# A change to a kernel

A Trainium2 kernel in raw Bass. Each change is traced through the code before it is run; then its result is given, and at the end why.

## The inputs

From the reference program:

~~~python
D_MODEL = 1024
BATCH = 1
SEQ = 512
DEPTH = 1
PLE_DIM = 256
D_MIX = D_MODEL
CONV_WIDTH = D_MIX // 2
CONV_HEADS = 8
POOL_WIDTH = D_MIX - CONV_WIDTH
POOL_WINDOWS = (2, 4, 8, 16)
POOL_GROUP = POOL_WIDTH // len(POOL_WINDOWS)
IN_PROJ_WIDTH = 3 * CONV_WIDTH + POOL_WIDTH
CONV_K = 3
PEER_HEADS = 8
PEER_QDIM = 256
PEER_HALF = PEER_QDIM // 2
N_KEYS = 128
N_EXPERTS = N_KEYS * N_KEYS
PEER_TOPK = 16
TOKEN_BLOCK = 128
EPS = 1e-6
DEPTH_2 = 2
CTX_LEN = 256
GRID_W = 64
N_MIXERS = 3
ROPE_BASE = 10000.0
BLOCK = 128
A_HEADS = 16
A_KV_HEADS = 4
A_GROUP = A_HEADS // A_KV_HEADS
A_HEAD_DIM = D_MODEL // A_HEADS
A_WIDTH = A_HEADS * A_HEAD_DIM
A_KV_WIDTH = A_KV_HEADS * A_HEAD_DIM
A_IN = 2 * A_WIDTH + 2 * A_KV_WIDTH
WINDOW = 128
B_HEADS = 16
B_NOPE = 64
B_ROPE = 32
B_V = 64
B_Q_LORA = D_MODEL // 2
B_KV_LORA = D_MODEL // 4
B_WIDTH = B_HEADS * B_V
B_IN = B_Q_LORA + B_KV_LORA + B_ROPE + B_WIDTH
C_INNER = 2 * D_MODEL
C_HEAD_DIM = 64
C_HEADS = C_INNER // C_HEAD_DIM
def setup_inputs(seed=0):
    out = dict(first_inputs(seed))
    for name, value in second_inputs(seed + 1).items():
        if name != "x":
            out[name + "_2"] = value
    return out
def setup_inputs(seed=0):
    import zlib
    import numpy as np
    out = dict(_drawn_inputs(seed))
    spreads = {}
    factors = {'g_ple': 7.696,
     'ctx_2': 3.675,
     'ada_b_2': 7.697,
     'norm_g_2': 8.0,
     'a_sink_2': 8.0,
     'b_q_norm_2': 8.0,
     'b_w_uq_2': 3.58,
     'b_kv_norm_2': 8.0}
    for name, (base, spread) in spreads.items():
        noise = np.random.default_rng([zlib.crc32(name.encode()), seed]).standard_normal(out[name].shape)
        drawn = base * np.exp(spread * noise) if base else spread * noise
        out[name] = __import__('jax').numpy.asarray(drawn.astype(out[name].dtype))
    for name, factor in factors.items():
        out[name] = (out[name] * factor).astype(out[name].dtype)
    return out
~~~

## The kernel

This version passes the check below. Parts that the changes do not touch are left out, as marked.

~~~python
import math
from collections import Counter
import numpy as np
import concourse.bass as bass
from concourse import mybir
from concourse.alu_op_type import AluOpType as ALU
F32 = mybir.dt.float32
F32R = mybir.dt.float32r
U32 = mybir.dt.uint32
AF = mybir.ActivationFunctionType
AX = mybir.AxisListType
P = 128
T = 512
NT = T // P
C = 256
TC = T + C
D = 1024
# ... lines 18 to 31 left out
GROUP = 8
JOB_ROWS = [0, 0, 6, 10, 10, 10, 10, 10]
ROW_LAG = sum(JOB_ROWS) + 6
STAGE = 32
STAGES = N // STAGE
BLOCK = 8
QUAD = 4
# ... lines 39 to 50 left out
    at, out = 0, {}
# ... lines 52 to 62 left out
NORMS = {"mix": (KC, T, 0), "ffn": (KC, T, 4), "ple": (KC, T, 0), "a_ctx": (KC, C, 3), "a_x": (KC, T, 2),
         "final": (KC, T, 3), "b_ctx": (KC, C, 7), "b_x": (KC, T, 6), "b_ckv_x": (2, T, 4), "b_ckv_ctx": (2, C, 3),
# ... lines 65 to 83 left out
    def tick(self, name, key, by=1):
        assert (name, key) not in self.value, (name, key)
        self.count[name] += by
        self.value[name, key] = self.count[name]
        return self.sem(name), by
    def at(self, name, key):
        value = self.known[name, key] if self.known else 1
        return self.sem(name), value
def write(nc, d, known):
    s = Signals(nc, known)
    tick, at = s.tick, s.at
# ... lines 95 to 105 left out
    def rounded(name, first, *shape):
        return nc.alloc_sbuf_tensor_at(name, [P, *shape], F32R, offset=SBUF_AT + first * T * 4)[
            tuple(slice(None) for _ in range(len(shape) + 1))]
# ... lines 109 to 112 left out
    c_both = rounded("ctx_both", 24, KC, 2 * C)
    ch, cl = c_both[:, :, 0:C], c_both[:, :, C:2 * C]
# ... lines 115 to 127 left out
    psum = nc.alloc_psum_tensor("psum", [P, 8 * T], F32)
    bank = [psum[:, b * T:(b + 1) * T] for b in range(8)]
# ... lines 130 to 132 left out
    def K(name, rows=slice(0, P)):
        first, n = CON[name]
        return con[rows, first:first + n]
# ... lines 136 to 163 left out
    hidden = area(10, HID_RING, N)
    weight = area(24, 2 * STAGES, BLOCK * STAGE)
    ada_w = [area(8 + 2 * j, D) for j in range(ADA_RING)]
    cond = area(12, 2, D)
    spent = area(89, D)
    x_rows = area(89, D)
    rows = [area(first, D) for first in (14, 72, 74, 80)]
    choice_f, chosen, row_act, row_w = (columns_at(91 * T + i * P, P) for i in range(4))
    row_acc = area(86, D)
    ada_v = ada[:, :, :, :, :].rearrange("p l s c j -> p (l s c j)")
    ada_b = vec[:, VEC["ada_b"][0]:VEC["ada_b"][0] + 48]
    ple_w, emb = area(76, 2, KC, P), area(82, 2, T)
    sig = [area(46, T), area(47, T)]
    ctx, hc = area(32, KC, C), area(36, KC, C)
    kt = area(40, 2, TC)
    vt = area(43, TC // P, 256)
    v_rows = [area(36, TC), columns_at(36 * T + TC, TC)]
    a_go = area(76, KC, TC)
    tmp = area(90, T)
    qr = [columns_at(8 * T + c * TC, TC) for c in range(5)] + [columns_at(72 * T + c * TC, TC) for c in range(2)] + [
        columns_at(88 * T, TC)]
    prob = [columns_at(first * T, 641) for first in (36, 38, 46, 90)]
    local_t = [[area(48, 4 * 3 * P), area(54, 4 * 3 * P)], [area(25, 4 * 3 * P), area(60, 4 * 3 * P)]]
    far_t = [[area(51, 2, TC), area(57, 2, TC)], [area(28, 2, TC), area(68, 2, TC)]]
    mask_r = rounded("mask_rounded", 24, T)
    SC = [psum[:, 0:2 * T], psum[:, 2 * T:4 * T]]
    PT = psum[:, 4 * T:6 * T]
    A_PT = [bank[4], bank[5]]
    SINK = T + C
    cq, ckv = area(40, 4, T), area(84, 2, TC)
    kh = [area(32, 2, TC), area(35, 2, TC)]
    qh = [area(38, 2, T), area(30, 2, T)]
    wv, vp = area(26, 2, D), area(48, TC // P, D)
    b_go = area(76, KC, T)
    pair_w = [area(72, 1152), area(87, 1152)]
    wq_at = (slice(0, 96), slice(96, 224))
    wq_v = [w[:, 0:896].rearrange("p (k n) -> p k n", n=224) for w in pair_w]
    wk_v = [w[:, 896:1152].rearrange("p (k n) -> p k n", n=128) for w in pair_w]
    b_prob = [columns_at(44 * T, TC), columns_at(44 * T + TC, TC), columns_at(60 * T, TC)]
    b_probt = [[area(first + 3 * half, TC // P, 2 * P) for half in range(2)] for first in (64, 10)]
    rope_rows = (slice(64, 96), slice(32, 64))
    head_rows = (slice(0, 96), slice(0, P))
    xn_a = area(11, 4, T)
    rstd_2 = area(91, T)
    gathered_2 = area(10, T)
    sums = {name: gathered_2 if name in ("final", "b_ctx") else gathered for name in GATHERED}
    inverse = {name: rstd_2 if name in ("a_ctx", "final", "b_ctx", "b_ckv_ctx") else rstd for name in NORMS}
    def square(name, c):
        return squares[SQUARES.index((name, c)) % SQUARE_RING][:, 0:NORMS[name][1]]
    def square_read(name, c):
        if name in GATHERED and c < KC - 1:
            return "gathered", (name, max(c, 1))
        return "norm_sum", (name, c)
    norm_src = {"mix": h, "ffn": h, "ple": h, "final": h, "a_x": h, "b_x": h, "out": h, "a_ctx": ctx, "b_ctx": ctx,
                "b_cq": cq, "b_ckv_x": ckv[:, :, 0:T], "b_ckv_ctx": ckv[:, :, T:TC]}
    norm_dst = norm_src | {"mix": xn, "ffn": xn, "ple": xn, "out": xn, "a_ctx": hc, "b_ctx": hc}
    def normed_at(name, c):
        return xn_a[:, c % 4, :] if name in ("a_x", "b_x") else norm_dst[name][:, c, :]
    def gain_of(name, c):
        of = {"mix": "g_mix", "ffn": "g_ffn", "ple": "g_ple", "final": "g_final", "out": "final_g", "b_cq": "q_norm",
              "b_ckv_x": "kv_norm", "b_ckv_ctx": "kv_norm"}
        if name in of:
            return V(of[name], c)
        if name == "a_x":
            return fin_gain[:, c:c + 1]
        layer, j = "ab".index(name[0]), int(name.endswith("ctx"))
        return ada[:, layer, 1, c, j:j + 1]
    def shift_of(name, c):
        if name in ("mix", "ffn", "ple"):
            return None
        layer, j = "ab".index(name[0]), int(name.endswith("ctx"))
        return ada[:, layer, 0, c, j:j + 1]
    def norm_parts(name):
        return (ch, cl) if name.endswith("ctx") else (xh, xl)
    A_JOBS, B_JOBS = 16 * (TC // P), 16 * NT
    PROBS = 3
    def a_job(j):
        i, rest = divmod(j, 2 * (TC // P))
        return i, rest % 2, rest // 2
    def b_job(j):
# ... lines 244 to 250 stand in the diff
    ADA_AT = {}
    for name, n in [("w_in", n) for n in range(16)] + [("w_o", n) for n in range(8)] + [
            ("w_q", n // 3 * 2 + n % 3 // 2) for n in range(24)]:
        ADA_AT.setdefault(unit(name, n), []).append(len([j for js in ADA_AT.values() for j in js]))
    def taken(n):
        if n < 4:
            return ("up_a", "up_v")[n % 2], n
        if n < 12:
            return ("c_gate", "z")[n % 2], (n - 4) // 2
        return "convolved", n - 12
    ROWS = []
    for n in range(ENTRIES + ROW_LAG):
        ROWS += [("u", n)] * (n < ENTRIES) + [("v", n - ROW_LAG)] * (n >= ROW_LAG)
    ROW_STEPS = [("job", j) for j in range(JOBS)] + [("up", n) for n in range(1, KEYS - UNDER_ROUTER)] + [
        ("down", e) for e in range(KEYS)]
    ROWS_AT = {step: [] for step in ROW_STEPS}
    LAST_ROWS = KEYS - 4
    used = rest = 0
    for step in ROW_STEPS:
        kind, n = step
        if kind == "job":
            more = JOB_ROWS[n]
        elif kind == "up":
            more = 1 + n % 3 // 2 if n < KEYS - UNDER_ROUTER - LAST_UPS else 2
        else:
            rest = rest or len(ROWS) - used
            more = (n + 1) * rest // LAST_ROWS - n * rest // LAST_ROWS if n < LAST_ROWS else 0
        ROWS_AT[step] = list(range(used, used + more))
        used += more
    FETCH_AT = {}
    for j in range(JOBS):
        for k, row in enumerate(ROWS_AT["job", j]):
            n = JOB_UNIT[j] + (k + 1) * (JOB_UNIT[j + 1] - JOB_UNIT[j]) // JOB_ROWS[j] + 1
            FETCH_AT.setdefault(min(n, UNDER_ROUTER), []).append(row)
    GELU_AT = {}
    for at_step, step in enumerate(ROW_STEPS):
        for j in ROWS_AT[step]:
            if ROWS[j][0] == "u" and ROWS[j][1] % GROUP == GROUP - 1:
                GELU_AT.setdefault(ROW_STEPS[at_step + 1], []).append(ROWS[j][1] // GROUP)
    def a_tiles(t):
        if t >= NT:
            return T, [4, 5]
        k0, k1 = max(0, t - 1), min(NT, t + 2)
        return T - (k1 - k0) * P, list(range(k0, k1)) + [4, 5]
    def tensor(PE):
        PE.wait_ge(*at("filled", "eps"))
        def norm_sums(name):
            chunks, width, b = NORMS[name]
            for c in range(chunks):
                PE.wait_ge(*at("squared", (name, c)))
                PE.matmul(bank[b][:, 0:width], ones[:, :], square(name, c), start=c == 0,
                          stop=c == chunks - 1).then_inc(*tick("norm_sum", (name, c)))
        def gathered_sums(name):
            chunks, width, b = NORMS[name]
            PE.wait_ge(*at("gathered", (name, chunks - 2)))
            PE.matmul(bank[b][:, 0:width], ones[:, :], sums[name][:, 0:width], start=True, stop=False)
            PE.wait_ge(*at("squared", (name, chunks - 1)))
            PE.matmul(bank[b][:, 0:width], ones[:, :], square(name, chunks - 1), start=False, stop=True).then_inc(
                *tick("norm_sum", (name, chunks - 1)))
        def chunk(u, b, k, parts, start, stop):
            w = u % 2
            if parts is not None:
                PE.wait_ge(*at("low", (parts, k)))
            PE.matmul(bank[b], wh[w][:, k, :], xh[:, k, :], start=start, stop=False)
            PE.matmul(bank[b], wh[w][:, k, :], xl[:, k, :], start=False, stop=False)
            last = PE.matmul(bank[b], wl[w][:, k, :], xh[:, k, :], start=False, stop=stop)
            if stop:
                last.then_inc(*tick("unit", u))
        def on_x_pair(u, banks, parts):
            PE.wait_ge(*at("weights", u))
            for i in range(KC + LAG):
                if i < KC:
                    chunk(u, banks[0], i, parts, i == 0, i == KC - 1)
                if i == LAG:
                    PE.wait_ge(*at("weights", u + 1))
                if i >= LAG:
                    chunk(u + 1, banks[1], i - LAG, None, i == LAG, i == KC - 1 + LAG)
        def dense(u, b, rh, rl, n, m, parts, ks, done, order=range(KC)):
            out, w = bank[b][0:m, 0:n], u % 2
            for k in order[:ks]:
# ... lines 331 to 346 left out
        def on_context(u, b, m=P, parts=None):
            w = u % 2
            PE.wait_ge(*at("weights", u))
            for k in range(KC):
                if parts is not None:
                    PE.wait_ge(*at("low", (parts, k)))
                if k:
                    PE.matmul(bank[b][0:m, 0:C], wl[w][:, k, 0:m], ch[:, k, :], start=False, stop=False)
                last = PE.matmul(bank[b][0:m, :], wh[w][:, k, 0:m], c_both[:, k, :], start=k == 0, stop=k == KC - 1)
                if k == 0:
                    PE.matmul(bank[b][0:m, 0:C], wl[w][:, k, 0:m], ch[:, k, :], start=False, stop=False)
# ... lines 358 to 394 left out
        for half in range(2):
# ... lines 396 to 399 left out
        def up_unit(i):
            if i >= 4:
                PE.wait_ge(*at("gelued", i - 4))
            elif i == 0:
                PE.wait_ge(*at("rooted", "ffn"))
            elif i >= 2:
                PE.wait_ge(*at("x_rows", i - 2))
            on_rest(unit("up", i), 4 + i % 4)
        def keys_of(job):
            t, heads = job // 2, range(job % 2 * 4, job % 2 * 4 + 4)
            for i in range(2):
# ... lines 411 to 413 left out
                elif job >= 2:
# ... lines 415 to 425 left out
        def scatter(i):
# ... lines 427 to 431 left out
            elif i == 0:
# ... lines 433 to 447 left out
        for e in range(KEYS):
# ... lines 449 to 452 left out
            for n in range(KC):
                if e == 0 and n < 4:
                    PE.wait_ge(*at("staged", QUADS - 4 + n))
                elif e == 0:
# ... lines 457 to 487 left out
        def rope(key, dst, b, rows, rot):
            PE.matmul(bank[b][0:rows, 0:T], rot, dst[0:rows, 0:T], start=True, stop=True).then_inc(
# ... lines 490 to 525 left out
            for t in range(TC // P):
                last = PE.transpose(PT[:, t * P:(t + 1) * P], v_rows[p][:, t * P:(t + 1) * P], K("ident"))
            last.then_inc(*tick("v_turned", p))
        v_turn(0)
        for n in range(KC):
            b = 2 * (n % 4)
            if n >= 4:
                PE.wait_ge(*at("a_silu", n - 4))
                PE.wait_ge(*at("a_gate_ctx", n - 4))
            elif n == 0:
                PE.wait_ge(*at("v_rows", 1))
                PE.wait_ge(*at("v_rows_ctx", 1))
            elif n == 2:
                PE.wait_ge(*at("vt", 1))
            elif n == 3:
                PE.wait_ge(*at("roped", ("k", 1)))
            on_both(unit("a_gate", n), b, b + 1)
            if n == 0:
                v_turn(1)
        def q_rope(i):
            PE.wait_ge(*at("qr", i))
            rope(("q", i), qr[i], 2 * (i % 4), P, K("rot_a"))
        for i in range(8):
            if i < 4:
                PE.wait_ge(*at("a_silu", 4 + i))
                PE.wait_ge(*at("a_gate_ctx", 4 + i))
            else:
                PE.wait_ge(*at("roped", ("q", i - 4)))
            on_both(unit("a_q", i), 2 * (i % 4), 2 * (i % 4) + 1)
            if i:
                q_rope(i - 1)
        q_rope(7)
        def a_scores(j):
            i, _, t = a_job(j)
            p = i % 2
            lo, tiles = a_tiles(t)
            both = [(SC[half], slice(64 * half, 64 * half + 64)) for half in range(2)]
            if j:
                PE.wait_ge(*at("exped", ("a", j - 2)))
                PE.wait_ge(*at("exped", ("a", j - 1)))
            else:
                PE.wait_ge(*at("mask_r", 0))
                for n in range(8):
                    PE.wait_ge(*at("roped", ("q", n)))
            for sc, rows in both:
                last = PE.matmul(sc[:, T:TC], qr[i][rows, t * P:(t + 1) * P], kt[rows, p, T:TC], start=True, stop=True)
            if t < NT:
                first = tiles[0]
                for sc, rows in both:
                    PE.matmul(sc[:, lo:T], qr[i][rows, t * P:(t + 1) * P], kt[rows, p, first * P:(tiles[-3] + 1) * P],
                              start=True, stop=False)
                sides = [0] * (t > 0) + [2] * (t < NT - 1)
                for sc, rows in both:
                    if len(sides) == 2:
                        out = sc[:, lo:T].rearrange("p (n c) -> p n c", c=P)[:, 0:3:2, :]
                        cut = mask_r[:, 0:3 * P].rearrange("p (n c) -> p n c", c=P)[:, 0:3:2, :]
                    elif sides == [2]:
                        out, cut = sc[:, T - P:T], mask_r[:, 2 * P:3 * P]
                    else:
                        out, cut = sc[:, lo:lo + P], mask_r[:, 0:P]
                    last = PE.matmul(out, mask_r[:, 3 * P:4 * P], cut, start=False, stop=True)
            last.then_inc(*tick("scored", ("a", j)))
        def a_turn(j):
            n = len(a_tiles(a_job(j)[2])[1])
            if j:
                PE.wait_ge(*at("prob_t", ("a", j - 2)))
                PE.wait_ge(*at("prob_t", ("a", j - 1)))
            for half in range(2):
                PE.wait_ge(*at("normed", ("a", j + half)))
                for b in range(n):
                    out = A_PT[half][:, b * P:(b + 1) * P] if b < 4 else bank[7][:, half * P:(half + 1) * P]
                    last = PE.transpose(out, prob[(j + half) % 4][:, b * P:(b + 1) * P], K("ident"))
            last.then_inc(*tick("prob_turned", ("a", j)))
        def turn(key, j, probs, n):
            PE.wait_ge(*at("normed", (key, j)))
            if j:
                PE.wait_ge(*at("prob_t", (key, j - 1)))
            for b in range(n):
                last = PE.transpose(PT[:, b * P:(b + 1) * P], probs[j % PROBS][:, b * P:(b + 1) * P], K("ident"))
            last.then_inc(*tick("prob_turned", (key, j)))
# ... lines 606 to 615 stand in the diff
                rows = slice(64 * half, 64 * half + 64)
                local, far = local_t[i % 2][half], far_t[i % 2][half]
                if piece < 2 or piece >= 6:
                    j = piece % 2
                    v = vt[:, 4 + j, kv * 64:(kv + 1) * 64]
                    if piece < 2:
                        last = PE.matmul(bank[6][rows, :], v, far[:, j, 0:T], start=j == 0, stop=False)
                    else:
                        last = PE.matmul(bank[6][rows, 0:C], v, far[:, j, T:TC], start=j == 0, stop=j == 1)
                else:
                    j = piece - 2
                    t0, t1 = max(0, j - 1), min(NT, j + 2)
                    cols = local[:, j * 3 * P + (t0 - j + 1) * P:j * 3 * P + (t1 - j + 1) * P]
                    last = PE.matmul(bank[6][rows, t0 * P:t1 * P], vt[:, j, kv * 64:(kv + 1) * 64], cols, start=False,
                                     stop=j == 3)
            if piece in (5, 7):
                last.then_inc(*tick("weighed", ("a", i, piece // 7)))
        a_scores(0)
        for j in range(0, A_JOBS, 2):
# ... lines 635 to 645 stand in the diff
            if n >= 3:
                PE.wait_ge(*at("a_out", n - 3))
            elif n < 2:
                PE.wait_ge(*at("exped", ("a", A_JOBS - 2 + n)))
            else:
                PE.wait_ge(*at("prob_t", ("a", A_JOBS - 1)))
            on_both(unit("a_out", n), 2 * (n % 3), 2 * (n % 3) + 1, parts=("a_go_x", "a_go_ctx") if n == 0 else (None, None))
        PE.wait_ge(*at("a_out", 3))
        on_context(unit("a_out", 6), 1)
        PE.wait_ge(*at("a_out", 4))
        on_context(unit("a_out", 7), 3)
        for k in range(KC):
            if k == KC // 2:
                gathered_sums("b_ctx")
            chunk(unit("a_out", 6), 0, k, None, k == 0, k == KC - 1)
        for k in range(KC):
            chunk(unit("a_out", 7), 2, k, None, k == 0, k == KC - 1)
        on_context(unit("b_kv"), 1, parts="b_ctx")
        gathered_sums("b_x")
        PE.wait_ge(*at("a_out", 5))
        on_context(unit("b_kv", 1), 5)
        PE.wait_ge(*at("a_out", 7))
        on_x_pair(unit("b_kv"), (0, 4), "b_x")
        on_both(unit("b_kr"), 2, 3, m=96)
        for n in range(4):
            if n >= 2:
                PE.wait_ge(*at("ckv_ctx", n - 2))
            on_x(unit("b_q", n), B_BANKS[n])
            if n == 0:
                PE.wait_ge(*at("kr_x", 1))
                PE.wait_ge(*at("ckv", 1))
                rope(("kr", 0), kh[0][:, 0, :], 0, 96, K("rot_b", slice(0, 96))[:, 0:96])
                norm_sums("b_ckv_x")
            elif n == 1:
                PE.wait_ge(*at("kr_ctx", 1))
                norm_sums("b_ckv_ctx")
        for n in range(KC):
            if n < 4:
                PE.wait_ge(*at("cq", n))
            elif n == 4:
                PE.wait_ge(*at("roped", ("kr", 1)))
            else:
                PE.wait_ge(*at("rooted", ("b_ckv_x", "b_ckv_ctx", "b_cq")[n - 5]))
            on_x(unit("b_gate", n), B_BANKS[n])
            if n == 0:
                norm_sums("b_cq")
        PE.wait_ge(*at("wv_loaded", 0))
        PE.wait_ge(*at("normed", ("b_ckv_ctx", 1)))
        for n in range(2 * (TC // P)):
            t, half = divmod(n, 2)
            if n < 8:
                PE.wait_ge(*at("b_silu", n))
            else:
                PE.wait_ge(*at("vp", n - 8))
            for k in range(2):
                last = PE.matmul(bank[B_BANKS[n % 8]], ckv[:, k, t * P:(t + 1) * P], wv[:, k, half * T:(half + 1) * T],
                                 start=k == 0, stop=k == 1)
            last.then_inc(*tick("v_up", n))
        def project(pair, step):
            w = pair % 2
            if step == 0:
                PE.wait_ge(*at(f"pair{w}_loaded", pair))
                if pair:
                    PE.wait_ge(*at("roped", ("qh", pair - 1, 1)))
                else:
                    PE.wait_ge(*at("vp", 9))
                    PE.wait_ge(*at("normed", ("b_cq", 3)))
                for k in range(2):
                    last = PE.matmul(bank[7], wk_v[w][:, k, :], ckv[:, k, 0:T], start=k == 0, stop=k == 1)
                last.then_inc(*tick("k_up", (pair, 0)))
            elif step == 1:
                PE.wait_ge(*at("k_head", (pair, 0)))
                for k in range(2):
                    last = PE.matmul(bank[7][:, 0:C], wk_v[w][:, k, :], ckv[:, k, T:TC], start=k == 0, stop=k == 1)
                last.then_inc(*tick("k_up", (pair, 1)))
            elif step % 2 == 0:
                i = step // 2 - 1
                if i:
                    PE.wait_ge(*at("roped", ("qh", pair, 0)))
                else:
# ... lines 726 to 735 left out
        def b_scores(j):
# ... lines 737 to 741 left out
            elif j == 0:
# ... lines 743 to 748 left out
        def b_weigh(pair, two, piece):
            if piece == 0:
                PE.wait_ge(*at("prob_t", ("b", 8 * pair + 4 * two + 3)))
                if pair and two == 0:
                    PE.wait_ge(*at("b_gated", pair - 1))
            for half in range(2):
                head = 2 * pair + half
                last = PE.matmul(bank[6][64 * half:64 * half + 64, two * 2 * P:(two + 1) * 2 * P],
                                 vp[:, piece, head * 64:(head + 1) * 64], b_probt[two][half][:, piece, :],
                                 start=piece == 0, stop=piece == 5)
            if piece == 5:
                last.then_inc(*tick("weighed", ("b", pair, two)))
# ... lines 761 to 764 left out
        for j in range(B_JOBS):
# ... lines 766 to 771 left out
            if j >= 4:
                for piece in range(sum(B_PIECES[:j % 4]), sum(B_PIECES[:j % 4 + 1])):
                    b_weigh((j - 4) // 8, (j - 4) // 4 % 2, piece)
        for piece in range(6):
            b_weigh(7, 1, piece)
        for n in range(KC):
# ... lines 778 to 780 left out
            elif n == 0:
                PE.wait_ge(*at("exped", ("b", B_JOBS - 1)))
                PE.wait_ge(*at("prob_t", ("b", B_JOBS - 1)))
            elif n == 3:
# ... lines 785 to 787 left out
    def scalar(ACT):
# ... lines 789 to 796 left out
        def square_chunk(name, c):
# ... lines 798 to 800 left out
            scale = {"a_x": V("g_final", c), "final": EPS ** 0.5}.get(name, 1.0)
# ... lines 802 to 899 left out
        for half in range(2):
# ... lines 901 to 906 left out
        def gelu_rows(step):
            for g in GELU_AT.get(step, []):
                part = row_act[:, g * GROUP:(g + 1) * GROUP]
                ACT.wait_ge(*at("row_used", ROWS.index(("u", (g + 1) * GROUP - 1))))
                ACT.activation(part, part, AF.Gelu_apprx_tanh).then_inc(*tick("row_act", g))
# ... lines 912 to 918 left out
        def stage_gates(i):
            half, where = i // (STAGE // QUAD), i % (STAGE // QUAD)
            if where == 0 and half >= 2:
                ACT.wait_ge(*at(f"g_out{half % 2}", half - 2))
            ACT.wait_ge(*at("scattered", i))
            ACT.activation(stage[half % 2][:, :, where * QUAD:(where + 1) * QUAD],
# ... lines 925 to 937 left out
        for n in range(1, KEYS - UNDER_ROUTER):
# ... lines 939 to 942 left out
            if n in (KEYS - UNDER_ROUTER - 5, KEYS - UNDER_ROUTER - 3):
                for part in (0, 1):
                    ACT.wait_ge(*at(f"g_out{part}", STAGES - 2 + part))
# ... lines 946 to 972 left out
        for n in range(KC):
# ... lines 974 to 984 left out
            elif n == 2:
# ... lines 986 to 988 left out
            elif n == 3:
# ... lines 990 to 1013 left out
        def a_silu_ctx(n):
            go = a_go[:, n, T:TC]
            ACT.wait_ge(*at("a_gate_ctx", n))
            ACT.activation(go, go, AF.Silu).then_inc(*tick("a_silu_ctx", n))
# ... lines 1018 to 1045 left out
        def a_turn(j):
# ... lines 1047 to 1049 left out
            local, far, pt = local_t[i % 2][half], far_t[i % 2][half], A_PT[half]
            if half == 0:
                ACT.wait_ge(*at("prob_turned", ("a", j)))
                if t == 0 and i >= 2:
                    ACT.wait_ge(*at("weighed", ("a", i - 2, 1)))
            if near:
                first = tiles[0] * 2 * P + (t + 1) * P
                where = local[:, first:first + near * 2 * P].rearrange("p (n c) -> p n c", c=2 * P)[:, :, 0:P]
                ACT.activation(where, pt[:, 0:near * P].rearrange("p (n c) -> p n c", c=P), AF.Copy)
            there = far[:, :, t * P:(t + 1) * P]
# ... lines 1060 to 1064 left out
            last.then_inc(*tick("prob_t", ("a", j)))
# ... lines 1066 to 1073 left out
        ACT.wait_ge(*at("a_gated", (7, 1)))
# ... lines 1075 to 1116 left out
        for n in range(4):
# ... lines 1118 to 1125 left out
            elif n == 1:
                root("b_ckv_x")
            elif n == 2:
# ... lines 1129 to 1148 left out
        def project(pair, step):
            k, q = kh[pair % 2], qh[pair % 2]
            if step < 2:
                cols, n = (slice(0, T), T) if step == 0 else (slice(T, TC), C)
# ... lines 1153 to 1157 left out
            elif step % 2 == 0:
# ... lines 1159 to 1164 left out
        def b_turn(j):
            pair, half, t = b_job(j)
            ACT.wait_ge(*at("prob_turned", ("b", j)))
            if half == 0 and t % 2 == 0 and pair:
                ACT.wait_ge(*at("weighed", ("b", pair - 1, t // 2)))
            ACT.activation(b_probt[t // 2][half][:, :, t % 2 * P:(t % 2 + 1) * P],
                           PT[:, 0:TC].rearrange("p (n c) -> p n c", c=P), AF.Copy).then_inc(*tick("prob_t", ("b", j)))
# ... lines 1172 to 1181 left out
        ACT.wait_ge(*at("weighed", ("b", 7, 0)))
# ... lines 1183 to 1195 left out
    def vector(DVE):
# ... lines 1197 to 1208 left out
        def normalise_chunk(name, c):
            DVE.scalar_tensor_tensor(normed_at(name, c), norm_src[name][:, c, :], gain_of(name, c),
                                     inverse[name][:, 0:NORMS[name][1]], ALU.mult, ALU.mult).then_inc(
# ... lines 1212 to 1233 left out
        def modulate(u):
            for j in ADA_AT[u]:
                DVE.wait_ge(*at(f"ada{j % ADA_RING}_in", j))
                for i in range(2):
                    if j and i == 0:
                        DVE.wait_ge(*at("ada_used", (j - 1, 0)))
                    DVE.scalar_tensor_tensor(ada_w[j % ADA_RING] if i else spent, ada_w[j % ADA_RING], 1.0,
                                             cond[:, i, :], ALU.mult, ALU.mult,
# ... lines 1242 to 1247 left out
        for n in range(16):
# ... lines 1249 to 1255 left out
            elif n % 2 and n < 12:
# ... lines 1257 to 1259 left out
                DVE.tensor_tensor(z[:, c, :], bank[n % 4], z[:, c, :], ALU.mult).then_inc(*tick(*taken(n)))
            elif n >= 8 and n % 2 == 0:
# ... lines 1262 to 1264 left out
                step(("conv1", c), DVE.scalar_tensor_tensor(y[:, 1:T], z[:, c, 0:T - 1], V("conv_w", c), y[:, 1:T],
                                                            ALU.mult, ALU.add))
                DVE.scalar_tensor_tensor(y[:, 0:T - 1], z[:, c, 1:T], V("conv_w", 8 + c), y[:, 0:T - 1],
                                         ALU.mult, ALU.add).then_inc(*tick("conv2", c))
            if n >= 12:
# ... lines 1270 to 1272 left out
                DVE.tensor_tensor(mix[:, c, :], bank[n % 4], mix[:, c, :], ALU.mult).then_inc(*tick(*taken(n)))
# ... lines 1274 to 1295 left out
        def finish_gates(job):
            t, cols = job // 2, slice(job % 2 * 64, job % 2 * 64 + 64)
# ... lines 1298 to 1301 left out
            DVE.tensor_tensor(gate[:, t, cols].rearrange("p (n k) -> p n k", k=TOPK), e,
                              tot.rearrange("p (t o) -> p t o", o=1).to_broadcast([P, NT, TOPK]), ALU.mult).then_inc(
                                  *tick("gated", job))
            DVE.wait_ge(*at("gated", job))
        def route(job):
            tile, cols = job // 2, slice(job % 2 * 64, job % 2 * 64 + 64)
# ... lines 1308 to 1363 left out
            for i in range(2):
                place = abf[:, i, :, :].rearrange("p t (k o) -> p (t k) o", o=1).to_broadcast([P, NT * TOPK, TOPK])
                step(("eq", job, i), DVE.tensor_tensor(eq, iota16, place, ALU.is_equal))
                for t in range(NT):
                    e = eq[:, t * TOPK:(t + 1) * TOPK, :]
                    last = DVE.tensor_tensor(
                        e, e, indf[:, i, t, :].rearrange("p (o a) -> p o a", o=1).to_broadcast([P, TOPK, TOPK]), ALU.mult)
# ... lines 1371 to 1374 left out
        def use_row(j):
            table, entry = ROWS[j]
            one = rows[j % ROW_RING]
            DVE.wait_ge(*at(f"row{j % ROW_RING}_in", j))
            if table == "u":
                if entry == 0:
                    DVE.wait_ge(*at("x_rows", 1))
                DVE.scalar_tensor_tensor(one, one, 1.0, x_rows, ALU.mult, ALU.mult,
                                         accum_out=row_act[:, entry:entry + 1]).then_inc(*tick("row_used", j))
                return
            group = slice(entry, entry + GROUP)
            if entry % GROUP == 0:
# ... lines 1387 to 1389 left out
                DVE.tensor_tensor(row_w[:, group], row_act[:, group], gate[:, 0, group], ALU.mult).then_inc(
# ... lines 1391 to 1393 left out
            if entry == 0:
                DVE.tensor_scalar(row_acc, one, weight_of, None, ALU.mult).then_inc(*tick("row_used", j))
            else:
                DVE.wait_ge(*at("row_used", ROWS.index(("v", entry - 1))))
                DVE.scalar_tensor_tensor(row_acc, one, weight_of, row_acc, ALU.mult, ALU.add).then_inc(
                    *tick("row_used", j))
        for job in range(JOBS):
            route(job)
            if job == 1:
                step("choice", DVE.scalar_tensor_tensor(choice_f, idx[0][:, 0, :], float(KEYS), idx[1][:, 0, :],
                                                        ALU.mult, ALU.add))
# ... lines 1405 to 1407 left out
        def one_hots(i):
# ... lines 1409 to 1416 left out
            for j in range(QUAD):
                t = first + j
                last = DVE.tensor_scalar(hot0[:, b * QUAD + j, :], iota, entry[0][:, t:t + 1], entry[2][:, t:t + 1],
                                         ALU.is_equal, ALU.mult)
# ... lines 1421 to 1428 left out
        def weigh_hidden(e):
# ... lines 1430 to 1434 left out
            DVE.tensor_tensor(one, one, gates, ALU.mult).then_inc(*tick("weighted", e))
# ... lines 1436 to 1455 left out
        step("biased", DVE.tensor_tensor(biased, biased, ada_b.rearrange("p (a o) -> p a o", o=1).to_broadcast([P, 48, 2]),
                                         ALU.add))
        ng = vec[:, VEC["norm_g"][0]:VEC["norm_g"][0] + 16].rearrange("p (l c) -> p l c", c=KC)
        for j in range(2):
            for layer in range(2):
                gain = ada[:, layer, 1, :, j]
                DVE.scalar_tensor_tensor(gain, gain, 1.0, ng[:, layer, :], ALU.add, ALU.mult).then_inc(
                    *tick("gains", (j, layer)))
        DVE.wait_ge(*at("gains", (0, 0)))
        first = VEC["g_final"][0]
        step("fin_gain", DVE.tensor_tensor(fin_gain[:, :], ada[:, 0, 1, :, 0], vec[:, first:first + KC], ALU.mult))
        sinks = vec[:, VEC["sink"][0]:VEC["sink"][0] + 16]
        DVE.wait_ge(*at("peer_added", 7))
        low_weights(unit("ple", 1))
        norm("ple")
        for n in range(KC):
            if n:
                low_weights(unit("ple", n) + 1)
            DVE.wait_ge(*at("sigmoid", n))
            DVE.wait_ge(*at("embedded", n))
            DVE.tensor_tensor(sig[n % 2], sig[n % 2], bank[4 + n % 4], ALU.mult).then_inc(*tick("ple_gated", n))
            DVE.wait_ge(*at("ple_gated", n))
            DVE.tensor_tensor(h[:, n, :], h[:, n, :], sig[n % 2], ALU.add).then_inc(*tick("ple_added", n))
            if n == 2:
                norm("a_ctx")
        DVE.wait_ge(*at("ple_added", 7))
        low_weights(unit("a_k", 1))
        norm("a_x")
        def rope(key, dst, b, rows, cos, sin, rotated=None):
            DVE.wait_ge(*at("rotated", rotated or key))
            DVE.tensor_tensor(tmp[rows, 0:T], bank[b][rows, 0:T], sin, ALU.mult).then_inc(*tick("rope_sin", key))
            step(("rope_cos", key), DVE.tensor_tensor(dst[rows, 0:T], dst[rows, 0:T], cos, ALU.mult))
            DVE.tensor_tensor(dst[rows, 0:T], dst[rows, 0:T], tmp[rows, 0:T], ALU.add).then_inc(*tick("roped", key))
            DVE.wait_ge(*at("roped", key))
        def context_sum(u, b, dst, rows=slice(0, P)):
            DVE.wait_ge(*at("unit_ctx", u))
            return DVE.tensor_reduce(dst, bank[b][rows, :].rearrange("p (a c) -> p c a", a=2), AX.X, ALU.add)
        def a_rope(key, dst, b):
            rope(key, dst, b, slice(0, P), K("cos_a"), K("sin_a"))
        for p in range(2):
            context_sum(unit("a_k", p), (0, 4)[p], kt[:, p, T:TC]).then_inc(*tick("kt_ctx", p))
        low_weights(unit("a_v", 0))
        a_rope(("k", 0), kt[:, 0, :], 6)
        low_weights(unit("a_v", 1))
        context_sum(unit("a_v", 0), 7, v_rows[0][:, T:TC]).then_inc(*tick("v_rows_ctx", 0))
        a_rope(("k", 1), kt[:, 1, :], 6)
        low_weights(unit("a_gate"))
        context_sum(unit("a_v", 1), 3, v_rows[1][:, T:TC]).then_inc(*tick("v_rows_ctx", 1))
        invert("final")
        for n in range(KC):
            u = unit("a_gate", n)
            low_weights(u + 1)
            normalise_chunk("final", n)
            context_sum(u, 2 * (n % 4) + 1, a_go[:, n, T:TC]).then_inc(*tick("a_gate_ctx", n))
        for i in range(8):
            u = unit("a_q", i)
            low_weights(u + 1)
            if i:
                a_rope(("q", i - 1), qr[i - 1], 2 * ((i - 1) % 4))
            context_sum(u, 2 * (i % 4) + 1, qr[i][:, T:TC]).then_inc(*tick("qr_ctx_sum", i))
            DVE.wait_ge(*at("qr_ctx_sum", i))
            DVE.tensor_scalar(qr[i][:, T:TC], qr[i][:, T:TC], A_SCALE, None, ALU.mult).then_inc(*tick("qr_ctx", i))
        a_rope(("q", 7), qr[7], 6)
        DVE.wait_ge(*at("a_silu_ctx", 7))
        def maxima(key, j, lo, hi, sink=None, scored=None):
            sc, sm = SC[j % 2], small[:, j % 16, :]
            DVE.wait_ge(*at("scored", (key, j if scored is None else scored)))
            if sink is not None:
                step(("sunk", j), DVE.tensor_copy(sc[:, SINK:SINK + 1], sinks[:, sink:sink + 1]))
            DVE.tensor_reduce(sm[:, 1:2], sc[:, lo:hi], AX.X, ALU.max, negate=True).then_inc(*tick("maxed", (key, j)))
        def normalise(key, j, probs, n):
            pr, sm = probs[j % len(probs)], small[:, j % 16, :]
            DVE.wait_ge(*at("exped", (key, j)))
            step(("inverse", key, j), DVE.reciprocal(sm[:, 3:4], sm[:, 2:3]))
            DVE.tensor_scalar(pr[:, 0:n], pr[:, 0:n], sm[:, 3:4], None, ALU.mult).then_inc(*tick("normed", (key, j)))
        def a_maxima(j):
            i, half, t = a_job(j)
            maxima("a", j, a_tiles(t)[0], SINK + 1, (i // 2) * 4 + 2 * (i % 2) + half if t == 0 else None,
                   j // 2 * 2)
        def a_normalise(j):
            normalise("a", j, prob, TC - a_tiles(a_job(j)[2])[0])
        def a_gates(i, part):
            chunk = (i % 2) * 4 + i // 2
            where, n = (slice(0, T), T) if part == 0 else (slice(T, TC), C)
            go = a_go[:, chunk, where]
            DVE.wait_ge(*at("weighed", ("a", i, part)))
            DVE.tensor_tensor(go, bank[6][:, 0:n], go, ALU.mult).then_inc(*tick("a_gated", (i, part)))
        a_maxima(0)
        a_maxima(1)
        for j in range(0, A_JOBS, 2):
# ... lines 1546 to 1559 stand in the diff
        for k in range(KC):
            low_part("a_go_ctx", k, a_go[:, k, T:TC], ch[:, k, :], cl[:, k, :])
        for k in range(KC):
            low_part("a_go_x", k, a_go[:, k, 0:T], xh[:, k, :], xl[:, k, :])
        def context_out(n, b):
            gain = ada[:, 0, 2, n, 1:2]
            DVE.wait_ge(*at("unit_ctx", unit("a_out", n)))
            step(("a_ctx_out", n), DVE.scalar_tensor_tensor(ctx[:, n, :], bank[b][:, 0:C], gain, ctx[:, n, :],
                                                            ALU.mult, ALU.add))
            DVE.scalar_tensor_tensor(ctx[:, n, :], bank[b][:, C:2 * C], gain, ctx[:, n, :],
                                     ALU.mult, ALU.add).then_inc(*tick("a_ctx_out", n))
        def x_out(n, b):
            DVE.wait_ge(*at("unit", unit("a_out", n)))
            DVE.scalar_tensor_tensor(h[:, n, :], bank[b], ada[:, 0, 2, n, 0:1], h[:, n, :], ALU.mult, ALU.add).then_inc(
                *tick("a_out", n))
        for n in range(6):
            low_weights(unit("a_out", n) + 1)
            context_out(n, 2 * (n % 3) + 1)
            x_out(n, 2 * (n % 3))
        low_weights(unit("a_out", 7))
        context_out(6, 1)
        context_out(7, 3)
        DVE.wait_ge(*at("a_ctx_out", 7))
        norm("b_ctx")
        x_out(6, 0)
        low_weights(unit("b_kv"))
        x_out(7, 2)
        low_weights(unit("b_kv", 1))
        DVE.wait_ge(*at("a_out", 7))
        norm("b_x")
        for n in range(2):
            context_sum(unit("b_kv", n), (1, 5)[n], ckv[:, n, T:TC]).then_inc(*tick("ckv_ctx", n))
        low_weights(unit("b_kr"))
        u = unit("b_kr")
        low_weights(u + 1)
        for i in range(2):
            context_sum(u, 3, kh[0][0:96, i, T:TC], slice(0, 96)).then_inc(*tick("kr_ctx", i))
        low_weights(unit("b_q", 1))
        DVE.wait_ge(*at("kr_ctx", 1))
        DVE.wait_ge(*at("kr_x", 1))
        for i in range(2):
            rope(("kr", i), kh[0][:, i, :], 0, rope_rows[i], K("cos_b", rope_rows[i]), K("sin_b", rope_rows[i]), ("kr", 0))
        DVE.tensor_copy(kh[1][64:96, 0, :], kh[0][64:96, 0, :])
        DVE.tensor_copy(kh[1][0:64, 1, :], kh[0][0:64, 1, :]).then_inc(*tick("kr_twice", 1))
        low_weights(unit("b_q", 2))
        norm("b_ckv_x")
        low_weights(unit("b_q", 3))
        norm("b_ckv_ctx")
        low_weights(unit("b_gate"))
        for n in range(KC - 1):
            low_weights(unit("b_gate", n) + 1)
            if n == 1:
                norm("b_cq")
        def b_maxima(j):
            maxima("b", j, 0, TC)
        def b_normalise(j):
            normalise("b", j, b_prob, TC)
        def b_rope(pair, i):
            rope(("qh", pair, i), qh[pair % 2][:, i, :], 7, rope_rows[i], K("cos_b", rope_rows[i]),
                 K("sin_b", rope_rows[i]))
        def b_gates(pair):
            gx = b_go[:, pair, 0:T]
            DVE.wait_ge(*at("weighed", ("b", pair, 1)))
            DVE.tensor_tensor(gx, bank[6], gx, ALU.mult).then_inc(*tick("b_gated", pair))
        b_rope(0, 0)
        b_rope(0, 1)
        b_maxima(0)
        b_maxima(1)
        b_normalise(0)
        for j in range(B_JOBS):
            pair, half, t = b_job(j)
            if pair and half == 0 and t == 2:
                b_gates(pair - 1)
            if j + 1 < B_JOBS:
                b_normalise(j + 1)
            if pair < 7 and j % 8 in (3, 5):
                b_rope(pair + 1, (j % 8 - 3) // 2)
            if j + 2 < B_JOBS:
                b_maxima(j + 2)
        b_gates(7)
# ... lines 1640 to 1643 left out
        for n in range(KC):
# ... lines 1645 to 1647 left out
            DVE.scalar_tensor_tensor(h[:, n, :], bank[b], ada[:, 1, 2, n, 0:1], h[:, n, :], ALU.mult, ALU.add).then_inc(
# ... lines 1649 to 1651 left out
    def gpsimd(POOL):
# ... lines 1653 to 1670 left out
        for g, w in enumerate(POOL_WINDOWS):
# ... lines 1672 to 1681 left out
            POOL.tensor_tensor(pooled[:, g, :], src[:, lo:lo + T], inv_count[:, g, :], ALU.mult).then_inc(
# ... lines 1683 to 1688 left out
        def fetch_row(j):
# ... lines 1690 to 1694 left out
            POOL.indirect_dma_start(rows[j % ROW_RING], None, d[f"{table}_rows"], bass.IndirectOffsetOnAxis(
                ap=chosen[:, entry:entry + 1].bitcast(U32), axis=0)).then_inc(*tick(f"row{j % ROW_RING}_in", j, 16))
        for i in range(UNDER_ROUTER + 1):
# ... lines 1698 to 1705 left out
            for row in FETCH_AT.get(i, []):
# ... lines 1707 to 1720 left out
    def sync(SP):
        def load_unit(u):
# ... lines 1723 to 1728 left out
            elif u < N_UNITS:
# ... lines 1730 to 1769 left out
        for n in range(1, KEYS - UNDER_ROUTER):
            store_hidden(UNDER_ROUTER + n)
            for part in range(STAGES):
                last = (part + 1) * (STAGE // QUAD) - 1
                if quads_before(n - 1) <= last < quads_before(n):
                    SP.wait_ge(*at("staged", last))
                    load(f"g_out{part % 2}", part, d["G"][part, :, :, :], stage[part % 2])
            if n == KEYS - UNDER_ROUTER - LAST_UPS + 2:
                for part in (0, 1):
                    SP.wait_ge(*at(f"g_out{part}", STAGES - 2 + part))
# ... lines 1780 to 1815 left out
def rope_tables(dim):
    rows = T // 64
    t = np.arange(rows * 64)
# ... lines 1819 to 1827 left out
    for half in range(2):
# ... lines 1829 to 1832 left out
def constants():
    out = np.zeros((P, N_CON), np.float32)
    def put(name, value, row=0):
        at = CON[name][0]
# ... lines 1837 to 1844 left out
    put("mask", np.where(np.abs(kj - P - qi) <= WINDOW, 0.0, MASKED).astype(np.float32))
# ... lines 1846 to 1920 left out
~~~

## The check

Each version is built for the chip and then run in the instruction-level simulator with its race detector on. The run must end, and the outputs must be finite and agree with the reference within bounds. A version can fail by a data race, a semaphore race, a deadlock, NaN or inf, wrong values, a read of memory that it has not written, or a refusal by the build. The simulator fills memory that was never written with NaN and refuses most reads of bytes that still belong to an earlier tile. The race detector takes semaphore waits and drains, with what follows from them, as order. Queue order serves between TensorE's matmuls and transposes, except in the row-tile case below; on another engine it does not order a compute instruction's write after an earlier compute instruction's read, whatever the distance. It also counts as data races, when nothing orders them, two engines on one PSUM bank and 32-partition quadrant, reads included; two matmuls from different row tiles of one tiling mode into one bank and quadrant; and two Pool instructions in which different Q7 cores both read or both write the same 16 partitions, the cores being counted from each operand's start partition. A wait on an engine's compute instruction covers its earlier compute instructions. Most reads of SBUF or PSUM bytes last written under another tensor's name are refused, padding included.

## Change 1, to the kernel above

~~~diff
--- before.py
+++ after.py
@@ -244,7 +244,7 @@
         pair, rest = divmod(j, 2 * NT)
         return pair, rest % 2, rest // 2
     B_BANKS = [6, 7, 1, 5, 0, 4, 3, 2]
-    A_PIECES = [(), (0, 1), (2, 3), (4, 5), (), (6, 7)]
+    A_PIECES = {5: (0, (0, 1)), 0: (1, (2, 3)), 1: (1, (4, 5)), 2: (1, (6, 7))}
     B_PIECES = [0, 2, 2, 2]
     def quads_before(n):
         return min(QUADS, n * QUADS // (KEYS - UNDER_ROUTER - LAST_UPS))
@@ -606,10 +606,12 @@
         def a_weigh(i, piece):
             if piece == 0:
                 for half in range(2):
-                    PE.wait_ge(*at("prob_t", ("a", 12 * i + 10 + half)))
+                    PE.wait_ge(*at("prob_t", ("a", 12 * i + 6 + half)))
                 if i:
                     PE.wait_ge(*at("a_gated", (i - 1, 1)))
             elif piece == 6:
+                for half in range(2):
+                    PE.wait_ge(*at("prob_t", ("a", 12 * i + 10 + half)))
                 PE.wait_ge(*at("a_gated", (i, 0)))
             for half in range(2):
                 kv = 2 * (i % 2) + half
@@ -635,11 +637,12 @@
             i, _, t = a_job(j)
             if j + 2 < A_JOBS:
                 a_scores(j + 2)
-            if i:
-                for piece in A_PIECES[t]:
-                    a_weigh(i - 1, piece)
+            back, pieces = A_PIECES.get(t, (0, ()))
+            if i >= back:
+                for piece in pieces:
+                    a_weigh(i - back, piece)
             a_turn(j)
-        for piece in range(8):
+        for piece in range(2, 8):
             a_weigh(7, piece)
         PE.wait_ge(*at("a_gated", (7, 1)))
         for n in range(6):
@@ -1546,14 +1549,11 @@
             i, _, t = a_job(j)
             a_normalise(j)
             a_normalise(j + 1)
-            if i >= 2 and t == 0:
-                a_gates(i - 2, 1)
+            if i and t in (2, 3):
+                a_gates(i - 1, t - 2)
             if j + 2 < A_JOBS:
                 a_maxima(j + 2)
                 a_maxima(j + 3)
-            if i and t == 4:
-                a_gates(i - 1, 0)
-        a_gates(6, 1)
         a_gates(7, 0)
         a_gates(7, 1)
         DVE.wait_ge(*at("a_gated", (7, 1)))
~~~

### Trace

Step 1. Hunks in order.
- `A_PIECES` changes from a list of piece tuples to a dict from t to (back, pieces). It covers t = 5, 0, 1 and 2.
- `a_weigh`: piece 0 waits `prob_t` 12i+6 and 12i+7 in place of 12i+10 and 12i+11. Piece 6 gains the waits on 12i+10 and 12i+11.
- The PE loop picks i−back from the dict, and the tail runs pieces 2 to 7 of i = 7. PSUM bank 6, `far_t`, `local_t` and `vt` are touched.
- The DVE loop: `a_gates(i-1, t-2)` at t = 2, 3, placed before the maxima. The `a_gates` calls at t = 0 and t = 4 and the trailing `a_gates(6, 1)` go. Bank 6, `a_go` and the semaphore `a_gated` are touched.

Step 2. Is every piece run exactly once and in order? `a_job` gives 12 jobs per i, with t = 0..5 at even j. At i=0, t=0..2 have back 1, so `if i >= back` skips them; t=3 and t=4 give `(0, ())`; t=5 (j=10) runs pieces 0, 1 of i=0. At i=1, t=0 (j=12) runs 2, 3 of 0, t=1 runs 4, 5, t=2 runs 6, 7, and t=5 (j=22) runs 0, 1 of 1. At i=7, t=0..2 finish i=6, and j=94 runs 0, 1 of 7. The tail `range(2, 8)` gives the other six. All 64 pieces appear once, so `weighed` ticks in the order (0,0), (0,1), (1,0) up to (7,1).

Step 3. Does the weaker wait at piece 0 cover what pieces 0 to 5 read? Pieces 0 and 1 read `far[:, j, 0:T]`, the queries of t = 0..3. ACT writes `there = far[:, :, t * P:(t + 1) * P]`, so columns 0:512 are complete after the jobs with t=3, which are 12i+6 and 12i+7. Pieces 2 to 5 read `local` at j·3P+(t0−j+1)P onward for t0..t1 within 0..3. ACT writes at `tiles[0] * 2 * P + (t + 1) * P` plus multiples of 2P. For key tile j that is 2jP+(t+1)P, the same address as j·3P+(t−j+1)P, and only t at most 3 has near tiles. Both halves are waited on, and a wait covers ACT's earlier jobs. The reads are covered.

Step 4. Can ACT write what PE is reading at t=5? The jobs of t=4 may still be in ACT. They write far columns 512:640, and those of t=5 write 640:768, for both key tiles. PE reads 0:512 of each 768-column row. In flat columns the reads are 0:512 and 768:1280, while the t=4 writes are 512:640 and 1280:1408. No bytes are shared, although the spans of the two patterns interleave. Overlap counted on bytes finds none.

Step 5. Pieces 6 and 7 read `far[:, j, T:TC]`, written at t=4 and 5. The old code had the wait on 12i+10+half at piece 0; it now stands at piece 6 for both halves. Nothing is lost with the moved wait.

Step 6. Is a far or local buffer overwritten too early? ACT at t == 0, i >= 2 waits `weighed` ("a", i-2, 1), the tick of piece 7 of i−2. PE now issues that piece at (i−1, t=2), earlier than before, and it still follows all reads of i−2. The other parity is a different pair of areas. The write-after-read stays closed.

Step 7. Bank 6 between users. Piece 5 ticks (i,0), DVE reads bank 6 in `a_gates(i,0)`, and piece 6 waits `a_gated` (i,0). Piece 7 ticks (i,1), DVE reads, and piece 0 of i+1 waits `a_gated` (i,1). PE does not touch bank 6 inside either window: scores use `SC`, banks 0 to 3, and turns use banks 4, 5 and 7. The open group of pieces 0 to 5 spans other matmuls and transposes, as before. The Trainium skill's PSUM page says a `first_mm` clears bits only in its own bank and written quadrants, so turns in other banks leave the partial sum alone. The two halves write partitions 0-63 and 64-127, separate quadrants, each with its own start.

Step 8. First use, now at j=10. Bank 6 last held the q rotation, read by `a_rope(("q", 7), qr[7], 6)`. `a_scores(0)` waits `roped` for all eight q, so that read is over. `vt` was waited on by PE at gate n == 2. The earlier first start is safe.

Step 9. DVE tick order: at i=1..7, t=2 gives (i−1,0) and t=3 gives (i−1,1), ending with (6,1) at i=7. Then (7,0) and (7,1) follow the loop. Each tick is made once, so dropping the separate `a_gates(6, 1)` leaves no gap and makes no duplicate.

Step 10. Deadlock: do the gates before the maxima block the chain? Take i=1, t=2, j=16. DVE normalises 16 and 17, which needs `exped` 16 and 17, hence `scored` 16, issued by PE in the trip j=14. In that trip pieces 4 and 5 of i=0 come right after `a_scores(16)` and contain no wait. So `weighed` (0,0) arrives without anything further from DVE. `a_gates(0,0)` runs and then maxima 18 and 19.

PE in trip j=16 issues `a_scores(18)` after `exped` 16 and 17, then piece 6 waits `prob_t` 10 and 11, which `a_turn(12)` already waited for, and `a_gated` (0,0), which DVE reaches without needing PE's later work. `a_turn(16)` needs `normed` 16 and 17, made before the gates. At t=3, `a_gates(0,1)` needs piece 7 from trip 16, which follows `a_scores(18)` and piece 6; `exped` 18 was needed already. No cycle.

Step 11. At (i, t=5), piece 0 waits `prob_t` 12i+6 and 12i+7. `a_turn(12i+8)` at t=4 waits the same pair, so nothing new is demanded of ACT. `a_gated` (i−1,1) comes from DVE at t=3, ahead of the normalises that `a_turn(12i+8)` used. This holds whatever order the omitted ACT loop uses.

Step 12. The end. At j=94 there are no further scores; pieces 0, 1 of 7 wait `a_gated` (6,1), made at (7, t=3), then `a_turn(94)`. The tail runs 2 to 5 and ticks (7,0). DVE, past its loop, gates (7,0). Piece 6 waits `prob_t` 94 and 95 from ACT after `a_turn(94)`, then `a_gated` (7,0). Piece 7 lets (7,1) follow, and PE waits `a_gated` (7,1) before the a_out units. That closes.

Step 13. `a_go` chunks are multiplied earlier now. DVE waits `a_silu_ctx` 7 before the loop, and PE waited `a_silu` 4 to 7 in the q loop ahead of any `weighed`. Each part is a separate column range and is gated once. Waits on `weighed` or `a_gated` in omitted ACT, SP or Pool lines cannot be seen; the printed ones still name the same completed work.

Step 14. Weighing. No printed line shows a fault. The riskiest new access is pieces 0 and 1 reading `far` while ACT fills t=4 of the same tile; it is closed by `far[:, j, 0:T]` against `far[:, :, t * P:(t + 1) * P]` with t at least 4, together with the wait on 12i+6+half. The expectation is a pass.

Verdict before the run: it passes the check (chance of passing: 90 in 100).

### Result

The version passed the check. It also gave the right result on a Trainium2 chip.

## Why change 1 passed

A near version failed with a data race:

~~~text
PsumBankConflict: PSUM bank conflict (core 0): PE WRITE(psum) and the earlier Activation READ(psum) both use PSUM bank 7, partitions 0-31, and nothing orders them: the earlier instruction is Activation instruction #1183 and engine PE is only synchronized with Activation instructions through #1177.
Prior Instruction I-17360 : ACT Activation out=[dt.float32@arena_49_set+35712:[[47104, 128], [1, 128]]] in=[dt.float32@psum_set+3712:[[4096, 128], [1, 128]], 0, 1, 0] func=ActivationFunctionType.Copy  update:S[prob_t]++1
[cut]
~~~

From that version to this one:

~~~diff
--- before.py
+++ after.py
@@ -609,10 +609,9 @@
                     PE.wait_ge(*at("prob_t", ("a", 12 * i + 6 + half)))
                 if i:
-                    PE.wait_ge(*at("a_gated", (i - 1, 0)))
+                    PE.wait_ge(*at("a_gated", (i - 1, 1)))
             elif piece == 6:
                 for half in range(2):
                     PE.wait_ge(*at("prob_t", ("a", 12 * i + 10 + half)))
-                if i:
-                    PE.wait_ge(*at("a_gated", (i - 1, 1)))
+                PE.wait_ge(*at("a_gated", (i, 0)))
             for half in range(2):
                 kv = 2 * (i % 2) + half
@@ -625,5 +624,5 @@
                         last = PE.matmul(bank[6][rows, :], v, far[:, j, 0:T], start=j == 0, stop=False)
                     else:
-                        last = PE.matmul(bank[7][rows, C:2 * C], v, far[:, j, T:TC], start=j == 0, stop=j == 1)
+                        last = PE.matmul(bank[6][rows, 0:C], v, far[:, j, T:TC], start=j == 0, stop=j == 1)
                 else:
                     j = piece - 2
@@ -1541,8 +1540,8 @@
         def a_gates(i, part):
             chunk = (i % 2) * 4 + i // 2
-            where, weighed = (slice(0, T), bank[6]) if part == 0 else (slice(T, TC), bank[7][:, C:2 * C])
+            where, n = (slice(0, T), T) if part == 0 else (slice(T, TC), C)
             go = a_go[:, chunk, where]
             DVE.wait_ge(*at("weighed", ("a", i, part)))
-            DVE.tensor_tensor(go, weighed, go, ALU.mult).then_inc(*tick("a_gated", (i, part)))
+            DVE.tensor_tensor(go, bank[6][:, 0:n], go, ALU.mult).then_inc(*tick("a_gated", (i, part)))
         a_maxima(0)
         a_maxima(1)
@@ -1551,9 +1550,9 @@
             a_normalise(j)
             a_normalise(j + 1)
+            if i and t in (2, 3):
+                a_gates(i - 1, t - 2)
             if j + 2 < A_JOBS:
                 a_maxima(j + 2)
                 a_maxima(j + 3)
-            if i and t in (2, 3):
-                a_gates(i - 1, t - 2)
         a_gates(7, 0)
         a_gates(7, 1)
~~~

The fragile place is bank 6, which carries both parts of every `i`: pieces 0 to 5 into 512 columns, then pieces 6 and 7 into `bank[6][rows, 0:C]`. Piece 6 opens with start, so it must not run before DVE has read part 0. `PE.wait_ge(*at("a_gated", (i, 0)))` holds it, and `a_gated` (i−1, 1) holds piece 0 of `i`.

The near version avoided that wait by writing part 1 to `bank[7][rows, C:2 * C]`. But `a_turn` also puts the fifth transposed block into `bank[7][:, half * P:(half + 1) * P]` for t = 1 and 2, and ACT copies it out.

The message names an ACT read at psum+3712, which is 7·512 + 128: bank 7, half 1. The PE write is likely piece 6, issued at t = 2 after `a_turn` of t = 1 and itself waiting on ACT only through `prob_t` of the previous `i`; the printed text cuts its id. The columns are disjoint, yet the Trainium skill's PSUM page says any two engines on one bank and quadrant at the same time collide.

Here weighing stays out of bank 7. In this loop its only PE writers are the turns of t = 1 and 2, each after both `prob_t` waits. The tighter `a_gated` waits do not form a cycle: piece 5 precedes the DVE gate, and that gate needs no later PE work.

The trace in hindsight. The forecast was right. Step 7 decided it: bank 6 alone for the weighing, scores in banks 0 to 3, turns in 4, 5 and 7, with `a_gated` (i,0) and (i,1) between users. It did not say that sharing bank 7 with the turns would collide, which is what the near run shows. The 64 pieces, the far columns 0:512 and 768:1280 against 512:640 and 1280:1408, and the waits at j = 16 and 94 recount correctly. The pass settles the doubt on omitted waits in step 13 for this run. Steps 3, 4 and 6 leaned on ACT's order of `a_turn` jobs, whose driving loop is left out.

To carry over. When accumulation pieces are moved to other trips of a pipelined loop, list for each PSUM bank they write every engine still reading that bank at the new trip, by bank and quadrant and not by column, and find the wait that covers it.
